# A change to a kernel

A Trainium2 kernel in raw Bass. Each change is traced through the code before it is run; then its result is given, and at the end why.

## The inputs

From the reference program:

~~~python
D_MODEL = 1024
BATCH = 1
SEQ = 256
DEPTH = 2
PLE_DIM = 256
SC_WIDTH = 512
SC_CONV = 3
GLA_HEADS = 4
GLA_DK = 64
GLA_DV = 128
GLA_GATE_RANK = 16
GLA_TAU = 16.0
GLA_CHUNK = 64
MLA_HEADS = 4
MLA_NOPE = 128
MLA_ROPE = 64
MLA_V = 128
MLA_Q_RANK = 256
MLA_KV_RANK = 128
ROPE_THETA = 10000.0
Q_BLOCK = 128
N_GROUPS = 8
EXPERTS_PER_GROUP = 8
N_EXPERTS = N_GROUPS * EXPERTS_PER_GROUP
TOP_K = 2
EXPERT_HIDDEN = 256
MOE_BLOCK = 128
DN_ALPHA = (2 * DEPTH) ** 0.25
DN_BETA = (8 * DEPTH) ** -0.25
LN_EPS = 1e-5
RMS_EPS = 1e-6
GLA_QK = GLA_HEADS * GLA_DK
GLA_VW = GLA_HEADS * GLA_DV
MLA_QK = MLA_NOPE + MLA_ROPE
MLA_VW = MLA_HEADS * MLA_V
IN_SPLIT_SIZES = (SC_WIDTH, SC_WIDTH, SC_WIDTH,
                  GLA_QK, GLA_QK, GLA_VW, GLA_GATE_RANK, GLA_VW,
                  MLA_Q_RANK, MLA_KV_RANK, MLA_ROPE,
                  D_MODEL, D_MODEL, D_MODEL)
BR_WIDTH = SC_WIDTH + GLA_VW + MLA_VW
kernel_name = "hybrid_conv_gla_mla_hmoe_deepnorm"
~~~

The reference program's inputs, by name, type and shape:

~~~text
x: float32 [1, 256, 1024]
p: float32 [2, 1, 256, 256]
positions: int32 [1, 256]
ln0_g: float32 [1024]
ln0_b: float32 [1024]
w_in: float32 [2, 1024, 6608]
w_conv: float32 [2, 3, 512]
w_gla_gate: float32 [2, 16, 256]
b_gla_gate: float32 [2, 256]
gla_norm_g: float32 [2, 128]
mla_q_norm_g: float32 [2, 256]
mla_kv_norm_g: float32 [2, 128]
w_uq: float32 [2, 256, 768]
w_ukv: float32 [2, 128, 1024]
w_br: float32 [2, 1536, 1024]
w_o: float32 [2, 1024, 1024]
ln1_g: float32 [2, 1024]
ln1_b: float32 [2, 1024]
w_grp: float32 [2, 1024, 8]
b_grp: float32 [2, 8]
w_exp: float32 [2, 1024, 8, 8]
b_exp: float32 [2, 8, 8]
w_gate: float32 [2, 64, 1024, 256]
w_up: float32 [2, 64, 1024, 256]
w_down: float32 [2, 64, 256, 1024]
ln2_g: float32 [2, 1024]
ln2_b: float32 [2, 1024]
w_ple_gate: float32 [2, 1024, 1024]
b_ple_gate: float32 [2, 1024]
w_ple_up: float32 [2, 256, 1024]
ln3_g: float32 [2, 1024]
ln3_b: float32 [2, 1024]
~~~

## The kernel

This version passes the check below. Parts that the changes do not touch are left out, as marked.

~~~python
from contextlib import ExitStack
import numpy as np
import concourse.bass as bass
from concourse import mybir
F32 = mybir.dt.float32
I32 = mybir.dt.int32
U32 = mybir.dt.uint32
ALU = mybir.AluOpType
ACT = mybir.ActivationFunctionType
AX = mybir.AxisListType
D, SEQ, DEPTH, PLE = 1024, 256, 2, 256
T, K = SEQ // 128, D // 128
# ... lines 13 to 15 left out
MH, NOPE, ROPE, MV, QR, KVR = 4, 128, 64, 128, 256, 128
NG, EPG, NE, HID = 8, 8, 64, 256
ALPHA = float((2 * DEPTH) ** 0.25)
LN_EPS, RMS_EPS = 1e-5, 1e-6
SCALE = float((NOPE + ROPE) ** -0.5)
NLG = NG + NE
C_B, C_C, C_X = 0, SC, 2 * SC
C_QK = 3 * SC
C_V = C_QK + 2 * GH * DK
C_LR = C_V + GH * DV
C_R = C_LR + LR
C_LAT = C_R + GH * DV
LAT = QR + KVR + ROPE
C_GATE = C_LAT + LAT
RING = 12
SLOT = 2048
GROUPS = NE // 4
OVER = 16
ALLG = GROUPS + OVER // 4
ROUND = 2
JOBS = ["xT0_lo", "xT0_hi", "xT1_lo", "xT1_hi", "lat", "grP", "gqk", "vecT", "glr", "z", "latT", "krT", "gvQ",
        "gvR", "qn", "qr", "kn", "vv", "ktT", "ab", "qrT", "AT", "sc0", "kv0", "kv2", "sc1", "cxP", "cxQ", "pT0", "pT1",
        "glao", "uT", "yc", "none", "none"]
DVE_STEPS = ["xs_rv_ready", "first_r", "ws_rv_ready", "vg_ready", "rs_ready", "xs_cx_ready", "ws_cx_ready", "t2_cx_ready",
             "t4_cx_ready", "u_ready", "asg0_ready", "x1_half", "gmax_ready", "dtop_ready", "asg_ready"]
BRANCHES = ("a", "c", "b")
BROW = {"a": 0, "b": 1, "c": 2}
for _b in BRANCHES:
# ... lines 44 to 51 stand in the diff
JOBS_OF = [len([j for j in JOBS[p::4] if j != "none"]) for p in range(4)]
UNITS = ["lat0", "lat1", "gr0", "gr1", "gqk0", "gqk1", "gv0", "gv1", "uq", "ukv", "ab0", "ab1", "ac0", "ac1",
         "ax0", "ax1"]
for _b in BRANCHES:
    UNITS += [f"gate_{_b}00", f"gate_{_b}10", f"gate_{_b}11", f"gate_{_b}01", f"wbr_{_b}0", f"wbr_{_b}1"]
UNITS += ["wo_00", "wo_01", "wo_10", "wo_11", "ln1"]
MOE0 = len(UNITS)
MOE_UNITS = ALLG * 12
TAIL = ["p", "pup", "pgw00", "pgw01", "pgw10", "pgw11", "bple", "ln2", "ln3"]
TAIL0 = MOE0 + MOE_UNITS
PER_LAYER = TAIL0 + len(TAIL)
OVERG = OVER // 4
MID = GROUPS // 2
LAST_DOWN = range(MOE0 + 12 * (ALLG - 1) + 8, MOE0 + 12 * ALLG)
SIG, MERGED, EARLY, LATE, XSLOT = RING + 1, RING, RING + 2, RING + 8, RING + 9
SLOTS = RING + 10
def split_runs(slots):
    runs, n = [], 0
    for end in (4, 8, 10, 12):
        while n < end:
            m, step = n + 1, None
            while m < end and XSLOT not in (slots[m - 1], slots[m]) and (slots[m] < RING) == (slots[n] < RING):
                d = slots[m] - slots[m - 1]
                if d <= 0 or step not in (None, d):
                    break
                step, m = d, m + 1
            runs.append((n, m))
            n = m
# ... lines 80 to 85 left out
    for L in range(DEPTH):
# ... lines 87 to 125 left out
def build(nc, a):
    ctx = ExitStack()
    with ctx:
        def sb(name, shape, dt=F32):
            return ctx.enter_context(nc.sbuf_tensor(name, shape, dt))
        def sem(name):
            return ctx.enter_context(nc.semaphore(name))
# ... lines 133 to 138 left out
        tri = sb("tri", [128, 128])
        ones = sb("ones", [128, 128])
# ... lines 141 to 251 left out
        NR = 4 * (ALLG + 1)
        rankx = v2(area(T * NR), T, NR)
# ... lines 254 to 258 left out
        cnt = v2(area(NE), NE)
# ... lines 260 to 269 left out
        asg = pads[:, 1296:1424].rearrange("p (t n) -> p t n", t=T)
# ... lines 271 to 298 left out
            "bcum_ready exps_ready gla_in_ready ktF_ready qr_ready "
            "ya_ready max0_ready exp0_ready "
            "soft0_ready max1_ready exp1_ready soft1_ready o_squares "
            "xp0_ready xp_ready gexp_ready etop_ready over_ready table_ready "
            "alpha_ready acc_begun router_sums_ready "
            "first_rv silu_ready_rs cs_ready ang_ready").split()}
        dve_steps = sem("dve_steps")
        for n in DVE_STEPS:
            ev[n] = dve_steps
        ws_ready, xs_ready = sem("weight_sums"), sem("x_sums")
        rv_full, rv_read = sem("rv_products"), sem("rv_products_read")
        cx_full, cx_read = sem("cx_products"), sem("cx_products_read")
        product_full, product_read = sem("product_full"), sem("product_read")
        branch_full, branch_read = sem("branch_products"), sem("branch_products_read")
        branch_ws, ys_ready = sem("branch_weight_sums"), sem("y_sums")
        sig_ready = sem("sig_ready")
        gate_summed, merged_ready = sem("gate_summed"), sem("merged_ready")
        sig_used, pgs_sig = sem("sig_used"), sem("ple_sigmoid")
        P_ready, gathered, xg_a, xg_d = sem("P_ready"), sem("gathered"), sem("xg_by_act"), sem("xg_by_dve")
        pwt_full, pwt_ready = sem("pwt_full"), sem("pwt_ready")
        h_full, silu_ready, h_ready = sem("h_full"), sem("silu_ready"), sem("h_ready")
        ht_full, ht_ready = sem("ht_full"), sem("ht_ready")
        y_low, y_full, y_ready, y_high = sem("y_low_full"), sem("y_full"), sem("y_ready"), sem("y_high")
        combined, last_parts = sem("combined"), sem("last_down_third_quarter")
        last_quarter, low_combined = sem("last_down_quarter"), sem("low_combined")
        out_done = sem("out_done")
        last_half, out_half = sem("last_half"), sem("out_half")
        last_low = sem("last_product_low")
# ... lines 327 to 336 stand in the diff
        def job(name):
            n = JOBS.index(name)
            return n % 4, len([j for j in JOBS[n % 4:n:4] if j != "none"])
        def pair(name):
            p = job(name)[0]
            return ps[:, 2 * p:2 * p + 2, :].rearrange("p a b -> p (a b)")
        def half(name, i):
            return ps[:, 2 * job(name)[0] + i, :]
        def place(h):
            return 2 * (h % 2) + h // 2
        def block_of(t, h):
            return 4 * (h % 2) + 2 * t + h // 2
        def wait_full(eng, name, L):
            p, i = job(name)
            eng.wait_ge(full[p], L * JOBS_OF[p] + (i + 1))
        def wait_free(eng, name, L):
            p, i = job(name)
            eng.wait_ge(free[p], L * JOBS_OF[p] + (i + 1))
        def wait_read(eng, name, L):
            p, i = job(name)
            eng.wait_ge(free[p], L * JOBS_OF[p] + (i + 2))
        def unit_pos(name):
            return UNITS.index(name) if name in UNITS else TAIL0 + TAIL.index(name)
        def slot_ap(i):
            if i < RING:
                return ring[:, i, :]
            if i == XSLOT:
                return x.rearrange("p t d -> p (t d)")
            o = slot0 + SLOT * (i - RING)
            return S[:, o:o + SLOT]
        def run_ap(slots):
# ... lines 368 to 370 left out
            if slots[0] == XSLOT:
                return slot_ap(XSLOT).unsqueeze(1)
# ... lines 373 to 398 left out
            def link(self, ins):
                self.c += 1
                ins.then_inc(self.s, 1)
                self.eng.wait_ge(self.s, self.base + self.c)
        def xT_turn(L, rnd, t):
            return 6 * L + 2 * rnd + t + 1
        def power(L, what, t=0):
# ... lines 406 to 409 left out
        def _(sp):
# ... lines 411 to 413 left out
            def wait_slot(q, L):
# ... lines 415 to 417 left out
                elif slot == XSLOT:
                    once(sp, "xp_ready", L)
                    once(sp, "acc_begun", L)
                elif slot == SIG:
                    sp.wait_ge(sig_used, 6 * L + 6)
                elif slot == MERGED:
                    wait_full(sp, "mT1_hi", L)
                elif slot in (EARLY + 1, EARLY + 2):
                    sp.wait_ge(sig_used, 6 * L + 6)
                elif slot == EARLY + 5:
                    wait_full(sp, "ybT", L)
                elif slot >= RING:
# ... lines 430 to 436 left out
            def small_loads(L):
# ... lines 438 to 444 left out
                sp.dma_start(gnorm[:, :], a["gla_norm_g"][L:L + 1, :].to_broadcast([128, DV])).then_inc(small, 16)
# ... lines 446 to 451 left out
                sp.dma_start(br[:, 0:NG], a["b_grp"][L:L + 1, :].to_broadcast([128, NG])).then_inc(small, 16)
                sp.dma_start(br[:, NG:NLG], a["b_exp"][L:L + 1, :].to_broadcast([128, NE])).then_inc(small, 16)
# ... lines 454 to 458 left out
            for L in range(DEPTH):
                for q, name in enumerate(UNITS):
                    if q == 4:
                        if L == 0:
                            sp.dma_start(slot_ap(PLAN[0]["carried"]), a["ln0"].rearrange("g d -> (g d)").unsqueeze(0)
                                         .to_broadcast([128, 2 * D])).then_inc(landed[PLAN[0]["carried"]], 16)
# ... lines 465 to 467 left out
                    elif name[:-1] in starts:
                        rows_unit(q, L, a["w_in"], 512 * int(name[-1]), 4, starts[name[:-1]], 512)
                    elif name == "uq":
                        rows_unit(q, L, a["w_uq"], 0, 2, 0, MH * (NOPE + ROPE))
                    elif name == "ukv":
                        rows_unit(q, L, a["w_ukv"], 0, 1, 0, MH * (NOPE + MV))
                    elif name.startswith("gate_"):
                        c0 = C_GATE + D * BROW[name[5]] + 512 * int(name[6])
                        rows_unit(q, L, a["w_in"], 512 * int(name[7]), 4, c0, 512)
                    elif name.startswith("wbr_"):
                        rows_unit(q, L, a["w_br"], 512 * BROW[name[4]], 4, 512 * int(name[5]), 512)
                    elif name.startswith("wo_"):
                        rows_unit(q, L, a["w_o"], 512 * int(name[4]), 4, 512 * int(name[3]), 512)
                    elif name == "ln1":
                        issue(q, L, a["ln1"][L:L + 1, :, :].rearrange("l g d -> l (g d)")
                              .to_broadcast([128, 2 * D]), slot_ap(PLAN[L]["slots"][q]))
# ... lines 484 to 494 left out
                def load_part(m, part, g=None, skipped=0):
# ... lines 496 to 500 left out
                    for n in part:
# ... lines 502 to 504 left out
                        elif n == n0:
# ... lines 506 to 550 left out
                for i, name in enumerate(TAIL):
                    q = TAIL0 + i
                    if name in ("ln2", "ln3"):
                        issue(q, L, a[name][L:L + 1, :, :].rearrange("l g d -> l (g d)")
                              .to_broadcast([128, 2 * D]), slot_ap(PLAN[L]["slots"][q]))
                    elif name == "p":
                        rows_unit(q, L, a["p"], 0, T, 0, PLE)
                    elif name == "pup":
                        rows_unit(q, L, a["w_ple_up"], 0, 2, 0, D)
                    elif name.startswith("pgw"):
                        rows_unit(q, L, a["w_ple_gate"], 512 * int(name[4]), 4, 512 * int(name[3]), 512)
                    elif name == "bple":
                        issue(q, L, a["b_ple_gate"][L:L + 1, :].to_broadcast([128, D]),
# ... lines 564 to 571 left out
        def _(pool):
# ... lines 573 to 590 left out
            pool.memset(ones[:, :], 1.0)
            pool.memset(tri[:, :], 1.0)
# ... lines 593 to 607 left out
            pool.affine_select(out=tri[:, :], in_=tri[:, :], compare_op=ALU.is_gt, fill=0.0, base=0,
# ... lines 609 to 627 left out
        def _(pe):
            mm = pe.matmul
            def start_job(name, L):
                wait_free(pe, name, L)
            def end_job(name, ins):
                ins.then_inc(full[job(name)[0]], 1)
            def fm(name, units, L, nk=K, rhs=None, release=True):
# ... lines 635 to 640 left out
                for m in range(4):
                    for k in range(nk):
                        ins = mm(out[:, m * SEQ:m * SEQ + SEQ], w[k // per][:, k % per, m * 128:m * 128 + 128],
# ... lines 644 to 649 left out
            def tm_tile(name, units, L, ncols, t):
# ... lines 651 to 653 left out
                for k in range(K):
# ... lines 655 to 660 left out
                    ins = mm(half(name, t)[:, 0:ncols], xT[:, k, 128 * t:128 * t + 128], w[k // 4][:, k % 4, :],
# ... lines 662 to 677 left out
            def product(out, lhsT, rhs, more=False, signal=None):
                last = lhsT.shape[1] - 1
                for k in range(last + 1):
                    ins = mm(out, lhsT[:, k, :], rhs[:, k, :], start=(k == 0 and not more), stop=(k == last),
                             skip_group_check=True)
# ... lines 683 to 691 left out
            def keep_clock(out, n):
                for _ in range(n):
                    mm(out, ident[:, :], ident[:, :].unsqueeze(1).to_broadcast([128, out.shape[1], 128]), start=True, stop=True)
# ... lines 695 to 712 left out
            def tm_quarter(name, unit_names, lhsT, L, t, n, between=None):
                start_job(name, L)
                for k in range(K):
# ... lines 716 to 719 left out
                    ins = mm(half(name, 0), lhsT[:, k, 128 * t:128 * t + 128], w[:, k % 4, :],
# ... lines 721 to 734 left out
            for L in range(DEPTH):
# ... lines 736 to 756 left out
                for k in range(K):
                    j, n = k % 4, (LR if k == K - 1 else 32)
                    ins = mm(pair("glr")[32 * j:32 * j + n, 0:SEQ], wl[:, LR * k:LR * k + n], xT[:, k, :],
# ... lines 760 to 772 left out
                for i in range(2):
                    ins = mm(pair("z")[:, i * SEQ:i * SEQ + SEQ], wgg[:, i * 128:i * 128 + 128], glrT,
# ... lines 775 to 802 left out
                for h in range(MH):
                    for k in range(2):
                        ins = mm(pair("qn")[:, h * SEQ:h * SEQ + SEQ], wuq[:, k, h, 0:NOPE], cqT[:, k, :],
# ... lines 806 to 811 left out
                for t in range(T):
                    for k in range(2):
                        ins = mm(half("qr", t)[:, 0:MH * ROPE], cqT[:, k, 128 * t:128 * t + 128],
# ... lines 815 to 819 left out
                for h in range(MH):
                    ins = mm(pair("kn")[:, h * SEQ:h * SEQ + SEQ], wukv[:, h, 0:NOPE], ckvT, start=True, stop=True)
                end_job("kn", ins)
                start_job("vv", L)
                for t in range(T):
                    ins = mm(half("vv", t), ckvT[:, 128 * t:128 * t + 128], wukv[:, :, NOPE:NOPE + MV],
# ... lines 826 to 837 left out
                end_job("ktT", mm(half("ktT", 1)[:, 0:2 * NLG], ones[:, :], router_sums, start=True, stop=True))
# ... lines 839 to 851 left out
                for t in range(T):
                    for h in range(GH):
                        o, rows_of_h = block_of(t, h) * 128, slice(64 * (h % 2), 64 * (h % 2) + 64)
                        ins = mm(pair("AT")[:, o:o + 128], ke[rows_of_h, h // 2, 128 * t:128 * t + 128],
                                 qpad[rows_of_h, h, 128 * t:128 * t + 128], start=True, stop=True)
                end_job("AT", ins)
                def scores(name, t, nkeys):
                    start_job(name, L)
                    for h in range(MH):
                        o = (h // 2) * nkeys
                        mm(half(name, h % 2)[:, o:o + nkeys], qnT[:, h, 128 * t:128 * t + 128], knT[:, h, 0:nkeys],
                           start=(h < 2), stop=False, skip_group_check=True)
                    for h in range(MH):
                        o, rows_of_h = (h // 2) * nkeys, slice(64 * (h % 2), 64 * (h % 2) + 64)
                        ins = mm(half(name, h % 2)[:, o:o + nkeys], qrT[rows_of_h, h // 2, 128 * t:128 * t + 128],
                                 krT[rows_of_h, h % 2, 0:nkeys], start=False, stop=True, skip_group_check=True)
# ... lines 868 to 873 left out
                def increments(name, chunks):
                    start_job(name, L)
                    for c in chunks:
                        p0, t = 64 * (c % 2), c // 2
                        for i in range(2):
                            ins = mm(half(name, c % 2)[:, i * 256:i * 256 + 256], kt[p0:p0 + 64, t, i, :],
# ... lines 880 to 922 left out
                for t in range(T):
                    for h in range(GH):
                        mm(half("glao", t)[:, h * 128:h * 128 + 128], ATm[:, block_of(t, h), :], vg[:, t, h * 128:h * 128 + 128],
                           start=(h == 0), stop=False, skip_group_check=True)
                for h in range(GH):
                    for c in (1, 2, 3):
                        t, p0 = c // 2, 64 * (c % 2)
                        ins = mm(half("glao", t)[p0:p0 + 64, h * 128:h * 128 + 128], qpad[:, h, 64 * c:64 * c + 64],
                                 St[:, c - 1, h // 2, (h % 2) * 128:(h % 2) * 128 + 128],
                                 start=False, stop=True, skip_group_check=True)
# ... lines 933 to 944 left out
                for h in range(MH):
                    o = h * SEQ
                    ins = mm(pair("yc")[:, o:o + SEQ], vm[:, 0, h * 128:h * 128 + 128], pT0[:, h, :],
                             start=True, stop=True, skip_group_check=True)
                    if h == 0:
                        flush(ins)
                    ins = mm(pair("yc")[:, o + 128:o + 256], vm[:, 1, h * 128:h * 128 + 128], pT1[:, h, :],
                             start=False, stop=True, skip_group_check=True)
# ... lines 953 to 1048 left out
                wait_read(pe, "mT0_lo", L)
                tm_quarter("wo00", wo, xT, L, 0, 0, {3: lambda: wait_read(pe, "mT0_hi", L)})
                merged_transposes(1, 0)
                merged_transposes(1, 1)
                tm_quarter("wo01", wo, xT, L, 0, 1)
                wait_xT("mT", L, 1)
                def mixed_transposes(t, n):
                    name = f"x1T{t}_{('lo', 'hi')[n]}"
                    start_job(name, L)
                    pe.wait_ge(mixed, 5 * L + 2 * t + n + 1)
                    for kk in range(4):
                        k = 4 * n + kk
                        ins = pe.transpose(half(name, 0)[:, kk * 128:kk * 128 + 128],
                                           x[:, t, k * 128:k * 128 + 128], ident[:, :])
                        if kk == 0:
                            flush(ins)
                    end_job(name, ins)
                def last_transposes(i):
                    if i == 0:
                        start_job("x1T1_hi", L)
                    pe.wait_ge(mixed, 5 * L + 4 + i)
                    for kk in (2 * i, 2 * i + 1):
                        ins = pe.transpose(half("x1T1_hi", i)[:, kk * 128:kk * 128 + 128],
                                           x[:, 1, 512 + kk * 128:640 + kk * 128], ident[:, :])
                    if i == 0:
                        ins.then_inc(x1T_low, 1)
                    else:
                        end_job("x1T1_hi", ins)
# ... lines 1077 to 1084 stand in the diff
                            pe.wait_ge(x1T_low, 2 * L + 2)
                        elif (t, k) == (1, 6):
                            wait_read(pe, "x1T1_hi", L)
                        ins = mm(out[:, 0:NLG], x1T_of[t][:, k, :], wr[:, k, :], start=(k == 0), stop=(k == K - 1))
                        if k == 0:
                            flush(ins)
                    if (t, n) == (0, 1):
                        end_job("logit0", ins)
# ... lines 1093 to 1104 stand in the diff
                tm_quarter("wo10", wo, xT, L, 1, 0, {3: first_tile_mixed})
                pe_release(2)
                logits(0, 0)
                logits(0, 1)
                def last_output_product():
                    start_job("wo11", L)
                    w = [unit(un, L).rearrange("p (k n) -> p k n", k=4) for un in wo[2:4]]
                    for i in range(2):
                        c = slice(256 * i, 256 * i + 256)
                        for k in range(K):
                            ins = mm(half("wo11", i)[:, c], xT[:, k, 128:256], w[k // 4][:, k % 4, c],
                                     start=(k == 0), stop=(k == K - 1), skip_group_check=True)
                            if (i, k) == (0, 0):
# ... lines 1118 to 1129 stand in the diff
                def begin_acc(t, part=0):
                    if part == 0:
                        start_job(f"acc{t}", L)
                    if t == 0:
                        pe.wait_ge(xfinal, xT_turn(L, 1, t))
                    for n in range(2):
                        if t == 1 and n != part:
                            continue
                        if (t, n) == (1, 0):
                            once(pe, "x1_half", L)
                        ins = mm(half(f"acc{t}", n), alpha_ident, x[:, t, 512 * n:512 * n + 512],
                                 start=True, stop=True, skip_group_check=True)
# ... lines 1142 to 1149 stand in the diff
                def gather_of_first_tile():
                    wait_read(pe, "logit0", L)
                    pe.wait_ge(x_ready, xT_turn(L, 1, 1) + 1)
                    pe.wait_ge(first_P, L + 1)
                    once(pe, "xp0_ready", L)
                    for k in range(K):
                        mm(ps[:, k // 4, (k % 4) * 128:(k % 4) * 128 + 128], xT[:, k, 0:128], Psel[0][:, 0, :],
                           start=(k % 4 == 0), stop=False, skip_group_check=True)
                def gather_of_second_tile(c):
                    pe.wait_ge(P_ready, c)
                    once(pe, "xp_ready", L)
                    for k in range(K):
                        ins = mm(ps[:, k // 4, (k % 4) * 128:(k % 4) * 128 + 128], xT[:, k, 128:256], Psel[0][:, 1, :],
                                 start=False, stop=True, skip_group_check=True)
                        if k == 3:
                            ins.then_inc(gathered_low, 1)
                    ins.then_inc(gathered, 1)
                gather_of_first_tile()
                keep_clock(ps[:, 7, :].rearrange("p (a n) -> p a n", a=4), IDLE["router"])
                begin_acc(1, 0)
                pe_release(1)
# ... lines 1171 to 1181 stand in the diff
                    n0, n1 = run_of(L, s, n)
                    if n == n0:
                        turn = 16 * PLAN[L][count][q]
                        each = 16 * (n1 - n0 if count == "over" else 1) * (1 if n < 10 else 2)
                        pe.wait_ge(arrived[leader_of(L, s, n)], turn if isinstance(step, int) else step * each + turn)
                    return slot_ap(PLAN[L]["slots"][q])
                def gather(c, pb):
                    pe.wait_ge(P_ready, c)
                    for k in range(K):
                        for t in range(T):
                            ins = mm(ps[:, k // 4, (k % 4) * 128:(k % 4) * 128 + 128], xT[:, k, 128 * t:128 * t + 128],
                                     Psel[pb][:, t, :], start=(t == 0), stop=(t == T - 1))
                        if k == 3:
                            ins.then_inc(gathered_low, 1)
                    ins.then_inc(gathered, 1)
                def gather_taken(c):
                    pe.wait_ge(xg_a, c)
                    pe.wait_ge(xg_d, c)
                def gate_up(s, arrived, count, step=0, first=False, between=None, taken=None):
                    for i in range(2):
                        w = [slot_of(s, 4 * i + j, arrived, count, step).rearrange("p (k n) -> p k n", k=K)
                             for j in range(4)]
                        for k in range(K):
                            if taken is not None and i == 0 and k % 4 == 0:
                                pe.wait_ge(xg_a if k == 0 else xg_d, taken)
                            for j in range(4):
                                ins = mm(ps[32 * j:32 * j + 32, 2, i * 256:i * 256 + 256],
                                         xgT[:, k, 32 * j:32 * j + 32], w[j][:, k, :],
# ... lines 1210 to 1232 left out
                def down(s, arrived, count, step=0, parted=False):
# ... lines 1234 to 1240 left out
                    for n, cc in order:
# ... lines 1242 to 1245 left out
                        elif parted and cc == 1:
                            pe.wait_ge((last_parts, last_quarter)[n], 64 * (L + 1))
                        for j in range(4):
                            ins = mm(ps[32 * j:32 * j + 32, n, :], hT[:, cc, 32 * j:32 * j + 32],
                                     w[j][:, cc, n * 512:n * 512 + 512], start=(cc == 0), stop=(cc == 1),
                                     skip_group_check=parted)
# ... lines 1252 to 1255 left out
                def combination(t, n):
                    return mm(half(f"acc{t}", n), PwT[:, 128 * t:128 * t + 128], ysb[:, n * 512:n * 512 + 512],
                              start=False, stop=True, skip_group_check=True)
# ... lines 1259 to 1269 left out
                def last_combine(c):
# ... lines 1271 to 1276 left out
                    end_job("acc0", combination(0, 1))
                    end_job("acc1", combination(1, 1))
# ... lines 1279 to 1287 left out
                def section(s0, ends):
# ... lines 1289 to 1303 left out
                    if first:
                        gather_of_second_tile(c0 + 1)
                        wait_read(pe, "rank", L)
# ... lines 1307 to 1344 left out
                def ple_up(n, t):
# ... lines 1346 to 1348 left out
                    for k in range(2):
                        ins = mm(half(f"pu{n}", t), pT[:, k, 128 * t:128 * t + 128],
# ... lines 1351 to 1370 left out
                def last_quarter_in_eighths():
                    start_job("pg11", L)
                    w = [unit(un, L).rearrange("p (k n) -> p k n", k=4) for un in pgw[2:4]]
                    for c in (slice(0, 256), slice(256, 512)):
                        for k in range(K):
                            ins = mm(half("pg11", c.start // 256)[:, c], xT[:, k, 128:256], w[k // 4][:, k % 4, c],
                                     start=(k == 0), stop=(k == K - 1), skip_group_check=True)
# ... lines 1378 to 1386 left out
        def _(act):
            ch = Chain(act, act_chain)
            link = ch.link
            def done(name, ins):
                ins.then_inc(free[job(name)[0]], 1)
            def copy_out(name, L, dst, src):
                wait_full(act, name, L)
                done(name, act.copy(dst, src))
# ... lines 1395 to 1402 left out
            def xT_low(prefix, L, t, gb):
# ... lines 1404 to 1413 left out
                else:
                    done(name, ins)
# ... lines 1416 to 1421 left out
            for L in range(DEPTH):
# ... lines 1423 to 1437 left out
                done("gqk", ins)
# ... lines 1439 to 1448 left out
                done("latT", ins)
# ... lines 1450 to 1484 left out
                for n, b in enumerate(BRANCHES):
# ... lines 1486 to 1488 left out
                    done(f"gate_{b}P", act.activation(sig[:, 0, 0, :], half(f"gate_{b}P", 0), ACT.Sigmoid))
# ... lines 1490 to 1508 left out
                wait_full(act, "logit0", L)
# ... lines 1510 to 1512 left out
                wait_read(act, "logit0", L)
                act.copy(pair("logit0"), unit("ln1", L)[:, 0:D]).then_inc(gain_ready, 1)
                mixed_copy(1, 0)
                act.wait_ge(x1T_low, 2 * L + 1)
                act.copy(x1T_of[1][:, 4:6, :], half("x1T1_hi", 0)[:, 0:256].rearrange("p (k n) -> p k n", k=2)).then_inc(x1T_low, 1)
                copy_out("x1T1_hi", L, x1T_of[1][:, 6:8, :], half("x1T1_hi", 1)[:, 256:512].rearrange("p (k n) -> p k n", k=2))
                act.wait_ge(second_logits, L + 1)
# ... lines 1520 to 1594 left out
        def _(dve):
            ch = Chain(dve, dve_chain)
            link = ch.link
            def done(name, ins):
                ins.then_inc(free[job(name)[0]], 1)
# ... lines 1600 to 1622 left out
            def xT_high(prefix, L, t, gb):
# ... lines 1624 to 1629 left out
                done(name, ins)
# ... lines 1631 to 1666 left out
            for L in range(DEPTH):
# ... lines 1668 to 1692 left out
                done("lat", ins)
# ... lines 1694 to 1729 left out
                done("vecT", dve.tensor_copy(vecT[:, :], pair("vecT")[:, 0:65]))
# ... lines 1731 to 1735 left out
                done("z", ins)
# ... lines 1737 to 1744 left out
                for i in range(2):
                    for c in range(4):
                        o = slice(64 * c, 64 * c + 64)
                        ins = dve.tensor_tensor_scan(bcum[:, i, o], ones[:, 0:64], zb[:, i, o], 0.0, ALU.mult, ALU.add)
# ... lines 1749 to 1754 left out
                link(dve.tensor_tensor(wr_bias, wr, vecT[:, 25:33].unsqueeze(2).to_broadcast([128, K, NLG]), ALU.mult))
                dve.tensor_reduce(router_sums[:, 0:NLG], wr_bias.rearrange("p k n -> p n k"), AX.X, ALU.add)
                link(dve.tensor_tensor(wr, wr, vecT[:, 17:25].unsqueeze(2).to_broadcast([128, K, NLG]), ALU.mult))
# ... lines 1758 to 1781 left out
                for t in range(T):
                    q1, q2 = qv[:, t, :, 0:32], qv[:, t, :, 32:64]
                    cb = cos[:, t, :].unsqueeze(1).to_broadcast([128, MH, 32])
                    sbb = sin[:, t, :].unsqueeze(1).to_broadcast([128, MH, 32])
# ... lines 1786 to 1789 left out
                done("qr", ins)
# ... lines 1791 to 1796 left out
                done("vv", ins)
# ... lines 1798 to 1801 left out
                ins = dve.scalar_tensor_tensor(wr, sums[:, NLG:2 * NLG].unsqueeze(1).to_broadcast([128, K, NLG]),
                                               -1.0 / D, wr, ALU.mult, ALU.add)
                done("ktT", ins)
# ... lines 1805 to 1819 left out
                ins = dve.copy_predicated(ATm[:, :, :],
                                          gmask[:, :].unsqueeze(1).to_broadcast([128, T * GH, 128]),
                                          pair("AT").rearrange("p (a n) -> p a n", n=128))
                done("AT", ins)
                def mask_and_max(t, name, sct, n):
# ... lines 1825 to 1830 left out
                    ins = dve.tensor_tensor(dst[:, :, :, n - 128:n], src[:, :, :, n - 128:n],
                                            smask[:, :].unsqueeze(1).unsqueeze(1).to_broadcast([128, 2, 2, 128]), ALU.add)
                    done(name, ins)
# ... lines 1834 to 1848 left out
                for c in (1, 2):
# ... lines 1850 to 1855 left out
                    if c == 1:
                        done("kv0", ins)
                        wait_read(dve, "kv0", L)
                    else:
                        done("kv2", ins)
# ... lines 1861 to 1880 left out
                def weight_sum(n, b, i):
# ... lines 1882 to 1888 left out
                    elif i == 1:
                        wait_unit(dve, f"gate_{b}00", L)
                        ins = dve.tensor_tensor(t2, w12, w11, ALU.add)
                    elif i == 2:
# ... lines 1893 to 1927 left out
                def norm_gain():
                    once(dve, "silu_ready_rs", L)
                    link(dve.tensor_tensor(rs.rearrange("p t h n -> p (t h) n"), rs.rearrange("p t h n -> p (t h) n"),
                                           gnorm[:, :].unsqueeze(1).to_broadcast([128, T * GH, DV]), ALU.mult))
                def attention_out():
# ... lines 1933 to 1939 left out
                    done("glao", ins)
# ... lines 1941 to 1947 left out
                def branch_weight_sum(n, b, i):
# ... lines 1949 to 1953 left out
                    elif i == 1:
                        wait_unit(dve, f"wbr_{b}0", L)
                        ins = dve.tensor_tensor(t2_branch, w12, w11, ALU.add)
                    elif i == 2:
# ... lines 1958 to 1974 left out
                def merged_high(t):
                    wait_full(dve, f"mT{t}_hi", L)
                    done(f"mT{t}_hi", dve.tensor_copy(xT[:, 4:8, 128 * t:128 * t + 128],
                                                      half(f"mT{t}_hi", 0).rearrange("p (k n) -> p k n", k=4)))
                def branch_out(n, b):
# ... lines 1980 to 1987 left out
                    def merge(t, h, value, of=None):
# ... lines 1989 to 1992 left out
                        else:
                            done(of, ins)
# ... lines 1995 to 2032 left out
                    done(f"br_{b}1", ins)
# ... lines 2034 to 2044 left out
                for n, b in enumerate(BRANCHES):
# ... lines 2046 to 2064 left out
                    elif n == 1:
# ... lines 2066 to 2076 left out
                    done(f"gate_{b}Q", ins)
# ... lines 2078 to 2092 left out
                def last_residual(i):
# ... lines 2094 to 2096 left out
                    else:
                        wait_full(dve, "wo11", L)
                    ins = dve.scalar_tensor_tensor(x[:, 1, o], x[:, 1, o], ALPHA, half("wo11", i)[:, c], ALU.mult, ALU.add)
                    ins.then_inc(mixed, 1)
                    dve.wait_ge(mixed, 5 * L + 4 + i)
                    if i == 1:
                        alone_inc(free[job("wo11")[0]])
# ... lines 2104 to 2106 left out
                def centre_and_gain(t):
# ... lines 2108 to 2112 left out
                    if t == 1:
                        dve.wait_ge(gain_ready, L + 1)
                        gain = pair("logit0")
# ... lines 2116 to 2132 left out
                def select(t):
                    dve.wait_ge(power_out, power(L, "ln1", t))
                    if t == 0:
                        wait_full(dve, "logit0", L)
                        done("logit0", dve.scalar_tensor_tensor(lg[:, 0, :], half("logit0", 0)[:, 0:NLG], rstd[:, 0:1],
                                                                br[:, :], ALU.mult, ALU.add))
                        wait_read(dve, "logit0", L)
                    else:
                        dve.wait_ge(second_logits, L + 1)
                        link(dve.scalar_tensor_tensor(lg[:, 1, :], half("rank", 1)[:, 0:NLG], rstd[:, 1:2],
                                                      br[:, :], ALU.mult, ALU.add))
                    alone(dve)
                    signalled("gmax_ready", t, dve.max(rt[:, t, 0:8], lg[:, t, 0:NG]))
                    link(dve.max_index(idx[:, t, :], rt[:, t, 0:8], lg[:, t, 0:NG]))
                    link(dve.tensor_copy(rt[:, t, 20:21], idx[:, t, 0:1]))
                    link(dve.tensor_scalar(rt[:, t, 32:40], iota[:, 0:NG], rt[:, t, 20:21], OTHER_GROUP,
                                           ALU.not_equal, ALU.mult))
                    o = by_group[:, t, :]
                    link(dve.tensor_tensor(o.rearrange("p (g e) -> p g e", e=EPG),
                                           lg[:, t, NG:NLG].rearrange("p (g e) -> p g e", e=EPG),
                                           rt[:, t, 32:40].unsqueeze(2).to_broadcast([128, NG, EPG]), ALU.add))
                    alone(dve)
                    signalled("dtop_ready", t, dve.max(rt[:, t, 8:16], o))
                    alone(dve)
                    link(dve.max_index(idx[:, 2 + t, :], rt[:, t, 8:16], o))
                    link(dve.tensor_copy(rt[:, t, 25:27], idx[:, 2 + t, 0:2]))
                    link(dve.tensor_scalar(asg[:, t, :], iota[:, :], rt[:, t, 25:26], None, ALU.is_equal))
                    ins = dve.scalar_tensor_tensor(asg[:, t, :], iota[:, :], rt[:, t, 26:27], asg[:, t, :],
                                                   ALU.is_equal, ALU.add)
# ... lines 2162 to 2172 stand in the diff
                    iota_b = iota[:, 0:32].unsqueeze(1).to_broadcast([128, 4, 32])
                    return dve.tensor_tensor(o, rankx[:, t, col].unsqueeze(2).to_broadcast([128, 4, 32]), iota_b,
                                             ALU.is_equal)
                residual(0, 0)
                residual(0, 1)
                moments(0)
                centre_and_gain(0)
                scale_and_bias(0)
                residual(1, 0)
                select(0)
                once(dve, "asg0_ready", L)
                rank(0)
                one_hot(0, slice(0, 4), 0).then_inc(first_P, 1)
                last_residual(0)
                last_residual(1)
                dve.bn_aggr(mv[:, 1, :], st6.rearrange("p t h s -> p (t h) s")).then_inc(power_in, 1)
                centre_and_gain(1)
                scale_and_bias(1)
                select(1)
# ... lines 2192 to 2198 stand in the diff
                dve.wait_ge(P_ready, L * ALLG + 1)
                def build_P(col, pb, n):
                    for t in range(T):
                        ins = one_hot(t, col, pb)
                    ins.then_inc(P_ready, 1)
                    dve.wait_ge(P_ready, n)
                def weigh_P(col, pb):
                    for t in range(T):
                        ins = dve.tensor_tensor(Pw[pb][:, t, :].rearrange("p (j r) -> p j r", j=4),
                                                Psel[pb][:, t, :].rearrange("p (j r) -> p j r", j=4),
                                                wx[:, t, col].unsqueeze(2).to_broadcast([128, 4, 32]), ALU.mult)
                    ins.then_inc(weights_ready, 1)
                once(dve, "etop_ready", L)
                once(dve, "gexp_ready", L)
                link(dve.scalar_tensor_tensor(rt[:, :, 23:24], rt[:, :, 19:20], 1.0, rt[:, :, 17:18], ALU.add, ALU.mult))
                link(dve.reciprocal(rt[:, :, 23:24], rt[:, :, 23:24]))
                link(dve.tensor_tensor(rt[:, :, 24:25], rt[:, :, 23:24], rt[:, :, 19:20], ALU.mult))
                for t in range(T):
                    dve.tensor_scalar(wx[:, t, 0:NE], iota[:, :], rt[:, t, 25:26], rt[:, t, 23:24], ALU.is_equal, ALU.mult)
                    ins = dve.tensor_scalar(PwT[:, 64 * t:64 * t + 64], iota[:, :], rt[:, t, 26:27], rt[:, t, 24:25],
                                            ALU.is_equal, ALU.mult)
                link(ins)
                link(dve.tensor_tensor(wx[:, :, 0:NE], wx[:, :, 0:NE], PwT[:, 0:128].rearrange("p (t e) -> p t e", t=2), ALU.add))
                weigh_P(slice(0, 4), 0)
                def table():
                    i16 = iota[:, 0:OVER].unsqueeze(2).to_broadcast([128, OVER, NE])
                    def over_e(ap):
                        return ap.unsqueeze(1).to_broadcast([128, OVER, NE])
                    link(dve.tensor_tensor_scan(cum, ones[:, 0:NE], nov, 0.0, ALU.mult, ALU.add))
# ... lines 2228 to 2234 left out
                    link(dve.tensor_tensor(big[0], over_e(iota[:, :]),
                                           ov[:, 0, :].unsqueeze(2).to_broadcast([128, OVER, NE]), ALU.is_equal))
                    for t in range(T):
                        link(dve.tensor_tensor(big[1], big[0], over_e(rankx[:, t, 0:NE]), ALU.mult))
                        link(dve.tensor_reduce(rankx[:, t, NE:NE + OVER], big[1], AX.X, ALU.add))
                        dve.tensor_tensor(rankx[:, t, NE:NE + OVER], rankx[:, t, NE:NE + OVER], ov[:, 2, :],
# ... lines 2241 to 2256 left out
                def count_overfull():
                    link(dve.tensor_scalar(nov, cnt, 32.0, None, ALU.is_gt))
                    for m in range(2, 8):
                        link(dve.scalar_tensor_tensor(nov, cnt, 32.0 * m, nov, ALU.is_gt, ALU.add))
# ... lines 2261 to 2340 left out
                def ple(t, n, stats=True):
                    o, name = slice(512 * n, 512 * n + 512), f"pg{t}{n}"
                    wait_full(dve, name, L)
                    done(name, dve.tensor_tensor(pgs[:, n, t, :], half(name, 0), unit("bple", L)[:, o], ALU.add))
# ... lines 2345 to 2349 left out
                def last_ple():
                    for i in range(2):
# ... lines 2352 to 2361 left out
                        else:
                            done("pg11", ins)
# ... lines 2364 to 2425 left out
~~~

## The check

Each version is built for the chip and then run in the instruction-level simulator with its race detector on. The run must end, and the outputs must be finite and agree with the reference within bounds. A version can fail by a data race, a semaphore race, a deadlock, NaN or inf, wrong values, a read of memory that it has not written, or a refusal by the build. The simulator fills memory that was never written with NaN and refuses most reads of bytes that still belong to an earlier tile.

## Change 1, to the kernel above

~~~diff
--- before.py
+++ after.py
@@ -44,8 +44,8 @@
     JOBS += [f"gate_{_b}P", f"gate_{_b}Q", f"br_{_b}0", f"br_{_b}1"]
     if _b == "a":
         JOBS += ["ybT"]
-JOBS += ["mT0_lo", "mT0_hi", "mT1_lo", "mT1_hi", "wo00", "wo01", "wo10", "wo11", "x1T0_lo", "x1T0_hi", "none", "none", "logit0", "x1T1_lo", "x1T1_hi", "none",
-         "none", "rank", "none", "none", "none", "none", "acc0", "acc1"]
+JOBS += ["mT0_lo", "mT0_hi", "mT1_lo", "mT1_hi", "wo00", "wo01", "wo10", "wo11", "x1T0_lo", "x1T0_hi", "none", "none", "logit0", "rank0", "x1T1_hi", "none",
+         "none", "x1T1_lo", "none", "none", "none", "rank", "none", "none", "none", "none", "acc0", "acc1"]
 JOBS += ["pu0", "pTr", "x2T0_hi", "pu1", "pg00", "x2T0_lo", "x2T1_hi", "pg10", "none", "x2T1_lo", "pg11", "none",
          "none", "pg01", "none", "none"]
 assert len(JOBS) % 4 == 0
@@ -327,10 +327,11 @@
         passed = sem("waits_passed")
         power_in, power_out = sem("power_in"), sem("power_out")
         eps_added, mixed = sem("eps_added"), sem("mixed")
-        first_rank, second_logits, first_P = sem("first_rank"), sem("second_logits"), sem("first_P")
+        second_logits, first_P = sem("second_logits"), sem("first_P")
         gathered_low = sem("gathered_low")
         first_half, first_evicted, last_gain = sem("first_x_low_normalised"), sem("first_xT_evicted"), sem("last_gain_in_psum")
         wo_low, gain_ready, x1T_low = sem("last_output_low"), sem("gain_in_psum"), sem("x1T_first_copied")
+        second_rank = sem("second_rank")
         weights_ready = sem("weights_ready")
         def bank(p, i=0):
             return 2 * (p % 4) + i
@@ -1077,8 +1078,8 @@
                 def logits(t, n):
                     if (t, n) != (1, 1):
                         wait_read(pe, f"x1T{t}_{('lo', 'hi')[n]}", L)
-                    if (t, n) == (0, 0):
-                        start_job("logit0", L)
+                    if n == 0:
+                        start_job(("logit0", "rank")[t], L)
                     out = half("logit0", 0) if t == 0 else half("rank", 1)
                     for k in range(4 * n, 4 * n + 4):
                         if (t, k) == (1, 4):
@@ -1093,12 +1094,9 @@
                     elif n == 1:
                         ins.then_inc(second_logits, 1)
                 def rank_of_first_tile():
-                    start_job("rank", L)
+                    start_job("rank0", L)
                     once(pe, "asg0_ready", L)
-                    r = half("rank", 0)
-                    mm(r[:, 0:NE], tri[:, :], asg[:, 0, :], start=True, stop=True, skip_group_check=True)
-                    mm(r[:, NE:3 * NE], ones[:, :], asg[:, 0, :].unsqueeze(1).to_broadcast([128, 2, NE]),
-                       start=False, stop=False, skip_group_check=True).then_inc(first_rank, 1)
+                    end_job("rank0", mm(half("rank0", 0)[:, 0:NE], tri[:, :], asg[:, 0, :], start=True, stop=True))
                 def first_tile_mixed():
                     mixed_transposes(0, 0)
                     mixed_transposes(0, 1)
@@ -1118,12 +1116,8 @@
                                 flush(ins)
                             if (i, k) == (0, K - 1):
                                 ins.then_inc(wo_low, 1)
-                            if (i, k) == (0, 5):
-                                mixed_transposes(1, 0)
-                            elif (i, k) == (1, 2):
+                            if (i, k) == (1, 2):
                                 rank_of_first_tile()
-                            elif (i, k) == (1, 6):
-                                last_transposes(0)
                     end_job("wo11", ins)
                 last_output_product()
                 pe_release(2)
@@ -1142,8 +1136,10 @@
                         if (t, n) == (0, 0):
                             flush(ins)
                     return ins
+                mixed_transposes(1, 0)
+                last_transposes(0)
+                last_transposes(1)
                 logits(1, 0)
-                last_transposes(1)
                 logits(1, 1)
                 once(pe, "alpha_ready", L)
                 begin_acc(0)
@@ -1171,11 +1167,12 @@
                 pe.wait_ge(xfinal, xT_turn(L, 1, 1))
                 pe.sem_inc(ring_free, pending[0])
                 pending[0] = 0
+                r, counts = half("rank", 0)[:, 0:NE], half("rank", 1)[:, 256:256 + NE]
+                mm(r, ones[:, :], asg[:, 0, :], start=True, stop=False, skip_group_check=True)
                 once(pe, "asg_ready", L)
-                r = half("rank", 0)
-                mm(r[:, NE:2 * NE], tri[:, :], asg[:, 1, :], start=False, stop=True, skip_group_check=True)
-                end_job("rank", mm(r[:, 2 * NE:3 * NE], ones[:, :], asg[:, 1, :], start=False, stop=True,
-                                   skip_group_check=True))
+                mm(r, tri[:, :], asg[:, 1, :], start=False, stop=True, skip_group_check=True).then_inc(second_rank, 1)
+                mm(counts, ones[:, :], asg[:, 0, :], start=True, stop=False, skip_group_check=True)
+                end_job("rank", mm(counts, ones[:, :], asg[:, 1, :], start=False, stop=True, skip_group_check=True))
                 begin_acc(1, 1).then_inc(ev["acc_begun"], 1)
                 def slot_of(s, n, arrived, count, step):
                     q = MOE0 + 12 * s + n
@@ -2162,11 +2159,16 @@
                     signal(("asg0_ready", "asg_ready")[t], ins)
                 def rank(t):
                     if t == 0:
-                        dve.wait_ge(first_rank, L + 1)
+                        wait_full(dve, "rank0", L)
                     else:
-                        wait_full(dve, "rank", L)
-                    link(dve.scalar_tensor_tensor(rankx[:, t, 0:NE], half("rank", 0)[:, t * NE:t * NE + NE], 1.0,
-                                                  asg[:, t, :], ALU.add, ALU.mult))
+                        dve.wait_ge(second_rank, L + 1)
+                    ins = dve.scalar_tensor_tensor(rankx[:, t, 0:NE], half(("rank0", "rank")[t], 0)[:, 0:NE], 1.0,
+                                                   asg[:, t, :], ALU.add, ALU.mult)
+                    if t == 0:
+                        done("rank0", ins)
+                        wait_read(dve, "rank0", L)
+                    else:
+                        link(ins)
                     link(dve.tensor_scalar(rankx[:, t, 0:NE], rankx[:, t, 0:NE], 1.0, None, ALU.subtract))
                 def one_hot(t, col, pb):
                     o = Psel[pb][:, t, :].rearrange("p (j r) -> p j r", j=4)
@@ -2192,7 +2194,8 @@
                 once(dve, "asg_ready", L)
                 rank(1)
                 one_hot(1, slice(0, 4), 0).then_inc(P_ready, 1)
-                done("rank", dve.tensor_copy(cnt, half("rank", 0)[:, 2 * NE:3 * NE]))
+                wait_full(dve, "rank", L)
+                done("rank", dve.tensor_copy(cnt, half("rank", 1)[:, 256:256 + NE]))
                 dve.memset(rankx[:, :, NE + OVER:NR], -1.0)
                 dve.memset(wx[:, :, NE + OVER:NR], 0.0)
                 wait_read(dve, "rank", L)
~~~

### Trace

1. The diff, hunk by hunk.
 - JOBS: at the old "x1T1_lo" place stands "rank0"; "x1T1_lo" moves four places on, "rank" four more; the segment grows from 24 to 28 entries.
 - Semaphores: `first_rank` goes, `second_rank` comes.
 - `logits`: n == 0 now starts "logit0" or "rank".
 - `rank_of_first_tile`: one product into `half("rank0", 0)[:, 0:NE]`, ended as its own job.
 - `last_output_product`: the transposes of tile 1 leave the wo11 loop; the rank call at (1, 2) stays.
 - After it: `mixed_transposes(1, 0)`, `last_transposes(0)`, `last_transposes(1)`, then both `logits(1, *)`.
 - Late rank products: r in half 0 columns 0:64, counts in half 1 columns 256:320.
 - DVE `rank`: new waits, sources and releases.
 - DVE count copy: `wait_full(dve, "rank", L)` and the new source.

2. Job positions. The first list has 35 entries; branch a adds 5, c and b add 4 each, giving 48, so the segment begins at residue 0. New residues: x1T0_hi 9 gives pair 1, logit0 12 pair 0, rank0 13 pair 1, x1T1_hi 14 pair 2, x1T1_lo 17 pair 1, rank 21 pair 1, acc0 26 pair 2, acc1 27 pair 3. The segment is 28 long, so later jobs keep their residues and the assertion on `len(JOBS) % 4` holds. Pair 1 is banks 2 and 3. JOBS_OF[1] rises by one; every printed wait computes from it.

3. Does every pair 1 job get exactly one full and one free increment? rank0: `end_job("rank0", ...)` and `done("rank0", ins)`. x1T1_lo: `end_job(name, ins)` in `mixed_transposes`, and the ACT `mixed_copy(1, 0)`, whose body is left out but serves a name. rank: `end_job("rank", ...)` and the DVE `done("rank", ...)`. With n jobs before x1T0_hi, free must reach n+2 for rank0, n+3 for x1T1_lo, n+4 for rank, n+5 for its read. PE issues rank0, x1T1_lo, rank in that order, so the counts agree, and L = 1 only adds JOBS_OF[1].

4. Is there a cycle around rank0? PE stops in wo11 at (1, 2) for asg0_ready. DVE's `select(0)` needs logit0, finished before `last_output_product`, and the power step. DVE then waits for rank0 full, which PE supplies without needing DVE again. DVE releases rank0, builds first_P and enters `last_residual(0)`. PE finishes wo11, so `wait_full(dve, "wo11", L)` is met. No edge runs back.

5. Transposes of tile 1. `mixed_transposes(1, 0)` needs rank0 read and mixed >= 5L+3; `residual(1, 0)` precedes `select(0)` on DVE. `last_transposes(0)` needs 5L+4 and the read of wo10; `last_transposes(1)` needs 5L+5 from `last_residual(1)`. All come from DVE before `centre_and_gain(1)`. ACT copies the gain after logit0 is read, then x1T1_lo, then waits x1T_low 2L+1, raises it to 2L+2, and copies the second half. PE waits for 2L+2 at k = 4 and for the x1T1_hi read at k = 6. The sequence can finish.

6. Could DVE overwrite x[:, 1] before the moved transposes read it? Formerly the low half and the first high quarter were read before wo11 became full, an ordering now lost. `last_transposes(1)` already ran after wo11, so `centre_and_gain(1)` must have had some order with it; a wait on x1T1_hi full would also cover the two earlier transposes, since PE matmuls complete in program order. The body's deciding lines, 2108 to 2112 and 2116 to 2132, are left out, so nothing printed shows a fault here and this cannot be settled further.

7. Bank conflicts while transposing. ACT reads bank 2 while PE writes banks 4 and 5; ACT reads bank 4 while PE may write bank 5. Logits enter bank 3 only after `wait_read(pe, "x1T1_lo", L)`. DVE reads bank 2 in `rank(0)` while PE writes bank 7. The Trainium skill's collision rule concerns one bank and quadrant, so these pairs are clear.

8. First rank arithmetic. rank0 holds the strict-triangle product of asg[0], formerly columns 0:64. The moving operand is [128, 64], the output one bank, with start and stop both set. In `rank(0)`, `wait_read(dve, "rank0", L)` follows `done`, so the subtract sees finished rankx; the second operation still uses `link`. The next free[1] increment, for x1T1_lo, is behind PE's wait on rank0's release, so it cannot stand in for it.

9. Late rank products. The first r product clears bank 2 with start=True; x1T1_lo was read by then, because `start_job("rank", L)` required it. asg[0] was made visible to PE by the earlier wait on asg0_ready. The second, start=False, adds tri times asg[1]: ones·asg0 + tri·asg1, equal to the old columns 64:128. Counts become ones·asg0 + ones·asg1, the old columns 128:192. The Trainium skill says start clears bits over a whole bank on the written quadrants, and r and counts sit in different banks, so neither group spoils the other.

10. Does counts, with start=True in bank 3, hit unread logits? It follows `once(pe, "asg_ready", L)`, which DVE signals after `select(1)` has consumed `half("rank", 1)[:, 0:NLG]`. DVE reads r in bank 2 after second_rank while PE writes counts in bank 3, again different banks. The copy to cnt comes after `wait_full(dve, "rank", L)`. Both halves are held until `wait_read(pe, "rank", L)` in the first section. Left-out lines before that wait cannot be judged; the printed calls there touch banks 0, 1 and 7.

11. Remaining counters. second_rank rises once per layer on PE and is awaited at L+1. `first_rank` has no remaining printed use. After `pe_release(2)` the `flush(ins)` in `mixed_transposes(1, 0)` sits on a PE instruction behind wo11's products; the later flush in `logits(1, 0)` follows it. The semaphore count is unchanged.

12. Weighing. Job numbering, group flags and values close. The riskiest access is the counts product restarting bank 3 over the second logits, closed by `once(pe, "asg_ready", L)` ahead of it. The residue is step 6, where x[:, 1] relies on unseen lines. The forecast is a pass.

Verdict before the run: it passes the check (chance of passing: 83 in 100).

### Result

The version passed the check.

## Why change 1 passed

A near version deadlocked:

~~~text
DeadlockException: Deadlock detected!
simulate(): machine quiescent with 19 timeline(s) still parked — deadlock:
  core 0 I-1813: parked on SemWait { wait: SyncWait { sync_type: semaphore, id: 232, ant_name: Some("power_in"), wait_mode: sem_ge_imm, wait_value: Some(4), wait_reg: None }, receive_overhead_ns: 35 }
  core 0 I-195: parked on SemWait { wait: SyncWait { sync_type: semaphore, id: 140, ant_name: Some("ring_free"), wait_mode: sem_ge_imm, wait_value: Some(38), wait_reg: None }, receive_overhead_ns: 0 }
[cut]
~~~

From that version to this one (the hunks that bear on the fault; 2 others are left out):

~~~diff
--- before.py
+++ after.py
@@ -45,6 +45,6 @@
     if _b == "a":
         JOBS += ["ybT"]
-JOBS += ["mT0_lo", "mT0_hi", "mT1_lo", "mT1_hi", "wo00", "wo01", "wo10", "wo11", "x1T0_lo", "x1T0_hi", "none", "none", "logit0", "x1T1_lo", "x1T1_hi", "none",
-         "none", "rank", "none", "none", "none", "none", "acc0", "acc1"]
+JOBS += ["mT0_lo", "mT0_hi", "mT1_lo", "mT1_hi", "wo00", "wo01", "wo10", "wo11", "x1T0_lo", "x1T0_hi", "none", "none", "logit0", "rank0", "x1T1_hi", "none",
+         "none", "x1T1_lo", "none", "none", "none", "rank", "none", "none", "none", "none", "acc0", "acc1"]
 JOBS += ["pu0", "pTr", "x2T0_hi", "pu1", "pg00", "x2T0_lo", "x2T1_hi", "pg10", "none", "x2T1_lo", "pg11", "none",
          "none", "pg01", "none", "none"]
@@ -1079,6 +1079,6 @@
                     if (t, n) != (1, 1):
                         wait_read(pe, f"x1T{t}_{('lo', 'hi')[n]}", L)
-                    if (t, n) == (0, 0):
-                        start_job("logit0", L)
+                    if n == 0:
+                        start_job(("logit0", "rank")[t], L)
                     out = half("logit0", 0) if t == 0 else half("rank", 1)
                     for k in range(4 * n, 4 * n + 4):
@@ -1095,10 +1095,7 @@
                         ins.then_inc(second_logits, 1)
                 def rank_of_first_tile():
-                    start_job("rank", L)
+                    start_job("rank0", L)
                     once(pe, "asg0_ready", L)
-                    r = half("rank", 0)
-                    mm(r[:, 0:NE], tri[:, :], asg[:, 0, :], start=True, stop=True, skip_group_check=True)
-                    mm(r[:, NE:2 * NE], ones[:, :], asg[:, 0, :], start=False, stop=False,
-                       skip_group_check=True).then_inc(first_rank, 1)
+                    end_job("rank0", mm(half("rank0", 0)[:, 0:NE], tri[:, :], asg[:, 0, :], start=True, stop=True))
                 def first_tile_mixed():
                     mixed_transposes(0, 0)
@@ -2163,7 +2159,15 @@
                     signal(("asg0_ready", "asg_ready")[t], ins)
                 def rank(t):
-                    dve.wait_ge((first_rank, second_rank)[t], L + 1)
-                    link(dve.scalar_tensor_tensor(rankx[:, t, 0:NE], half("rank", 0)[:, t * NE:t * NE + NE], 1.0,
-                                                  asg[:, t, :], ALU.add, ALU.mult))
+                    if t == 0:
+                        wait_full(dve, "rank0", L)
+                    else:
+                        dve.wait_ge(second_rank, L + 1)
+                    ins = dve.scalar_tensor_tensor(rankx[:, t, 0:NE], half(("rank0", "rank")[t], 0)[:, 0:NE], 1.0,
+                                                   asg[:, t, :], ALU.add, ALU.mult)
+                    if t == 0:
+                        done("rank0", ins)
+                        wait_read(dve, "rank0", L)
+                    else:
+                        link(ins)
                     link(dve.tensor_scalar(rankx[:, t, 0:NE], rankx[:, t, 0:NE], 1.0, None, ALU.subtract))
                 def one_hot(t, col, pb):
~~~

The easiest place to break is pair 1's job order. `start_job` calls `wait_free`, so a job waits until every earlier entry of its pair in JOBS has been released. PE reaches `rank_of_first_tile()` at `(i, k) == (1, 2)` of wo11, while `mixed_transposes(1, 0)` now follows the whole loop.

This version lists pair 1 as x1T0_hi, rank0, x1T1_lo, rank. With n jobs before x1T0_hi, `start_job("rank0", L)` needs free at n+2, supplied by the x1T0_hi read that `logits(0, 1)` already awaited. DVE's `done("rank0", ins)` then frees x1T1_lo, and rank starts only in `logits(1, 0)`.

The near version kept x1T1_lo before rank and called `start_job("rank", L)` inside wo11. That waits for the read of x1T1_lo, whose transposes PE issues only after wo11: PE waits on its own later work. DVE stays at first_rank, never reaching `last_residual` or the tile 1 `bn_aggr` that increments `power_in`. That fits the parked `power_in` wait; the `ring_free` wait is likely downstream. PE's own wait is not in the printed part of the message.

The starting kernel had the same order, but called `mixed_transposes(1, 0)` at `(0, 5)`, before rank. The rule comes from the code: the order of issue must follow JOBS within a pair.

The trace in hindsight. The forecast was right. Step 3 decided it: "PE issues rank0, x1T1_lo, rank in that order", with free at n+2, n+3 and n+4; the recount agrees. Step 4's search for a cycle names only asg0_ready at the rank0 start, so the `start_job` wait is covered by step 3 alone. Step 12 put the riskiest access at the counts product in bank 3; the near version failed by the job order instead.

Steps 6 and 10 rested partly on left-out lines. For the simulated run, the pass settles step 6's doubt over x[:, 1] and step 10's doubt over unseen lines before the rank read; nothing is settled for a chip, not run.

To carry over. When a change moves a producer past another job that shares its PSUM pair, compare the engine's issue order with the pair's order in the job list, because each start waits for the release of every earlier entry.
